# A change to a kernel

A Trainium2 kernel in Tile. Each change is traced through the code before it is run; then its result is given, and at the end why.

## The inputs

From the reference program:

~~~python
D_MODEL = 1024
BATCH = 1
SEQ = 256
DEPTH = 1
MEM_LEN = 256
SSD_HEADS = 16
SSD_HEAD_DIM = 64
SSD_INNER = SSD_HEADS * SSD_HEAD_DIM
SSD_GROUPS = 4
SSD_STATE = 128
SSD_CONV = 4
SSD_CHUNK = 128
SSD_XBC = SSD_INNER + 2 * SSD_GROUPS * SSD_STATE
ATT_HEADS = 16
ATT_HEAD_DIM = 64
ATT_WIDTH = ATT_HEADS * ATT_HEAD_DIM
KV_RANK = 256
IDX_HEADS = 16
IDX_DIM = 64
TOPK_MAX = 256
Q_BLOCK = 128
MEM_HEADS = 4
MEM_HEAD_DIM = D_MODEL // MEM_HEADS
D_FF = 2816
ALPHA = (2.0 * DEPTH) ** 0.25
BETA = (8.0 * DEPTH) ** -0.25
LN_EPS = 1e-5
RMS_EPS = 1e-6
IN_SPLITS = (D_MODEL, D_MODEL, SSD_INNER, SSD_XBC, SSD_HEADS,
             ATT_WIDTH, KV_RANK, IDX_HEADS * IDX_DIM, IDX_DIM, IDX_HEADS)
D_IN = 2 * D_MODEL + SSD_INNER + SSD_XBC + SSD_HEADS + ATT_WIDTH + KV_RANK + IDX_HEADS * IDX_DIM + IDX_DIM + IDX_HEADS
_first_inputs = first_inputs
_narrow_inputs = first_inputs
DEPTH_2 = 2
CHUNK = 64
N_A_LAYERS = DEPTH_2 // 2
N_B_LAYERS = DEPTH_2 - N_A_LAYERS
TOP_K = 2
def setup_inputs(seed=0):
    out = dict(first_inputs(seed))
    for name, value in second_inputs(seed + 1).items():
        if name != "x":
            out[name + "_2"] = value
    for name, value in third_inputs(seed + 2).items():
        if name != "x":
            out[name + "_3"] = value
    return out
def setup_inputs(seed=0):
    import zlib
    import numpy as np
    out = dict(_drawn_inputs(seed))
    spreads = {}
    factors = {'q_norm_a_3': 8.0,
     'k_norm_a_3': 8.0,
     'q_norm_b_3': 8.0,
     'k_norm_cmp_3': 8.0,
     'k_norm_sel_3': 8.0,
     'k_norm_win_3': 8.0,
     'cmp_pos_k_3': 8.0,
     'cmp_pos_v_3': 6.624}
    for name, (base, spread) in spreads.items():
        noise = np.random.default_rng([zlib.crc32(name.encode()), seed]).standard_normal(out[name].shape)
        drawn = base * np.exp(spread * noise) if base else spread * noise
        out[name] = jnp.asarray(drawn.astype(out[name].dtype))
    for name, factor in factors.items():
        out[name] = (out[name] * factor).astype(out[name].dtype)
    return out
~~~

## The kernel

This version passes the check below. Parts that the changes do not touch are left out, as marked.

~~~python
import math
from contextlib import ExitStack
from functools import partial
import numpy as np
import concourse.bass as bass
import concourse.tile as tile
from concourse import mybir
F32 = mybir.dt.float32
F32R = mybir.dt.float32r
I32 = mybir.dt.int32
U8 = mybir.dt.uint8
AF = mybir.ActivationFunctionType
OP = mybir.AluOpType
# ... lines 14 to 18 left out
class K:
    def __init__(self, tc, ctx, inp):
        self.tc, self.nc, self.inp = tc, tc.nc, inp
        pool = lambda name, bufs, **kw: ctx.enter_context(tc.tile_pool(name=name, bufs=bufs, **kw))
        self.raw = pool("raw", 4)
        self.wh = pool("wh", 4)
        self.wl = pool("wl", 4)
        self.big = pool("big", 12)
        self.work = pool("work", 1)
        self.small = pool("small", 3)
        self.const = pool("const", 1)
        self.mm = pool("mm", 3, space=PSUM)
        self.ps = pool("ps", 5, space=PSUM)
        self.consts = {}
        self.mark = None
        self.pend = []
    def const_in(self, name, queue=None):
        if name not in self.consts:
            src = self.inp["c_" + name]
            t = self.const.tile(list(src.shape), F32, name="c_" + name)
            if queue is not None:
                queue.dma_start(t, src)
            else:
                self.load(t, src)
            self.consts[name] = t
        return self.consts[name]
    def u8(self, dtype=F32, name="u8"):
        return self.big.tile([128, 2048], dtype, name=name, tag="u8")
    def act8(self, dtype=F32, name="u8"):
        return self.u8(dtype, name).rearrange("p (c t) -> p c t", c=8)
    def operand(self, name="u8", c=8):
        return self.u8(F32R, name).rearrange("p (t c n) -> p t c n", c=c, n=128)
    def tok(self, name="u8"):
        return self.u8(F32, name).rearrange("p (t d) -> p t d", t=2)
    def w(self, kb, shape=None, dtype=F32, name="w"):
        t = self.work.tile([128, 256 * kb], dtype, name=name, tag=f"w{kb}", bufs={1: 7, 2: 4, 4: 5}[kb])
        if shape is None or len(shape) == 1:
            return t if shape is None else t[:, :shape[0]]
        names = "abcd"[:len(shape)]
        return t[:, :int(np.prod(shape))].rearrange(f"p ({' '.join(names)}) -> p {' '.join(names)}", **dict(zip(names, shape)))
    def bcast(self, src, n, name):
        t = self.w(1 if n <= 256 else 4, [n], F32, name)
        self.load(t, bass.AP(tensor=src.tensor, offset=src.offset, ap=[[0, 128], [1, n]]))
# ... lines 62 to 68 left out
    def split(self, H, L, src):
        self.nc.scalar.copy(H, src)
        self.nc.vector.tensor_tensor(L, src, H, op=OP.subtract)
    def weights(self, w, k0, g, cols):
        segs = cols if isinstance(cols, list) else [cols]
        n = sum(m for _, m in segs)
        raw = self.raw.tile([128, 2048], F32, name="wr")
        rv = raw[:, :g * n].rearrange("p (g n) -> p g n", g=g)
        o = 0
        for c0, m in segs:
            if callable(w):
                self.mark = w(rv[:, :, o:o + m], k0, g, c0, m)
            else:
                src = w[k0 * 128:(k0 + g) * 128, c0:c0 + m].rearrange("(g p) n -> p g n", p=128)
# ... lines 83 to 86 left out
        for j in range(0, g, per):
            m = min(per, g - j)
            H = self.wh.tile([128, 1024], F32R, name="wh")
            L = self.wl.tile([128, 1024], F32R, name="wl")
# ... lines 91 to 94 left out
        todo, self.pend = self.pend, []
# ... lines 96 to 99 left out
        self.pend = [f for f in [f() for f in todo] if callable(f)]
# ... lines 101 to 103 left out
    def linear(self, xs, w, cols, evac, tiles=2, rows=128):
        nc = self.nc
        kn = len(xs)
        for blk in cols:
            segs = blk if isinstance(blk, list) else [blk]
            n = sum(m for _, m in segs)
            sub = [(c, min(512, n - c)) for c in range(0, n, 512)]
            acc = [[self.mm.tile([128, 512], F32, name="mm") for _ in sub] for _ in range(tiles)]
            step = 8 if n <= 256 else min(4, 2048 // n)
            group = 8 if tiles == 2 else step
            starts = [0] + list(range(kn % group or group, kn, group))
            for k0, k1 in zip(starts, starts[1:] + [kn]):
                g = k1 - k0
                ws = []
                for j in range(0, g, step):
                    ws += self.weights(w, k0 + j, min(step, g - j), blk)
                for t in range(tiles):
                    for j in range(g):
                        h, l = (v[:, t, :rows] for v in xs[k0 + j])
                        first, last = k0 + j == 0, k0 + j == kn - 1
                        wh, wl = ws[j]
                        for i, (c, m) in enumerate(sub):
                            p = acc[t][i][:rows, :m]
                            nc.tensor.matmul(p, h, wh[:, c:c + m], start=first, stop=False)
                            nc.tensor.matmul(p, h, wl[:, c:c + m], start=False, stop=False)
                        for i, (c, m) in enumerate(sub):
                            nc.tensor.matmul(acc[t][i][:rows, :m], l, wh[:, c:c + m], start=False, stop=last)
            col = lambda i: segs[i][0] if len(segs) == len(sub) else segs[0][0] + sub[i][0]
            self.evacuate([partial(evac, t, col(i), sub[i][1], acc[t][i][:rows, :sub[i][1]]) for t in range(tiles) for i in range(len(sub))])
    def linear_t(self, xs, w, cols, evac, pairs=False):
        nc = self.nc
        kn = len(xs)
        for blk in cols:
            c0, n = self.extent(blk)
            m = n // 128
            acc = [self.mm.tile([128, 2, 256], F32, name="mm") for _ in range((m + 1) // 2)]
            for k0 in range(0, kn, 4):
                g = min(4, kn - k0)
                ws = self.weights(w, k0, g, blk)
                for i in range(m):
                    s = slice(i * 128, i * 128 + 128)
                    o = acc[i // 2][:, i % 2].rearrange("p (t n) -> p t n", t=2)
                    for j in range(g):
                        h, l = xs[k0 + j]
                        k = k0 + j
                        wh, wl = ws[j]
                        first = k == 0 and i % 2 == 0
# ... lines 151 to 160 left out
    def transpose_split(self, src, t, out, c0, n, pool=None):
        nc = self.nc
        ident = self.const_in("ident")
        for c in range(0, n, 4):
            m = min(4, n - c)
            p = (pool or self.ps).tile([128, 4, 128], F32, name="ps" if pool is None else "mm")
            for j in range(m):
                nc.tensor.transpose(p[:, j], src[:, (c + j) * 128:(c + j + 1) * 128], ident)
            a = c0 + c
            H, L = out
            self.split(H[:, t, a:a + m], L[:, t, a:a + m], p[:, :m])
# ... lines 172 to 190 left out
    def setup(self):
        ident = self.const_in("ident", self.nc.scalar)
        self.mask = self.const.tile([128, 128], F32R, name="mask")
        self.nc.vector.tensor_scalar(self.mask, ident, NEG, None, op0=OP.mult)
        self.mhalf = self.const.tile([128, 1], F32, name="mhalf")
        self.nc.gpsimd.memset(self.mhalf, -0.5)
        one = self.const.tile([128, 1], F32, name="ones")
        self.nc.gpsimd.memset(one, 1.0)
        self.ones = one.to_broadcast([128, 128])
        self.nc.scalar.copy(self.small.tile([128, 1], F32, name="first"), one)
# ... lines 201 to 216 left out
    def residual_norm(self, x, alpha, eps, gb, out):
        nc = self.nc
        st = {}
        def evac(t, c0, n, p):
            if t not in st:
                st[t] = (self.w(4, name="res"), self.small.tile([128, 2, 6], F32, name="bn"))
            r, s = st[t]
            nc.vector.scalar_tensor_tensor(r[:, c0:c0 + n], x[:, t, c0:c0 + n], alpha, p, op0=OP.mult, op1=OP.add)
            nc.vector.bn_stats(s[:, c0 // 512], r[:, c0:c0 + n])
            if c0 + n == D:
                self.normalize(r, s, eps, gb, out[:, t])
        return evac
    def ffn(self, xs, w_in, w_out, hidden, make):
        nc = self.nc
        n = hidden // 128
        tiles = [(self.operand("hh"), self.operand("hl")) for _ in range((n + 7) // 8)]
        for c0 in range(0, hidden, 512):
            w = min(512, hidden - c0)
            sg = self.w(4, [2, 512], name="sg")
            def gate(t, c, m, p):
# ... lines 237 to 243 left out
            if c0 == 0:
                evac = make()
        self.linear(self.pairs(tiles, n), w_out, [(0, 512), (512, 512)], evac)
    def load_rows(self, src, kb, name):
        t = self.w(kb, list(src.shape[1:]), F32, name)
        self.load(t, src)
        return t
# ... lines 251 to 264 left out
    def sigmoid(self, out, x, half=0.5):
# ... lines 266 to 287 left out
def attend64(k, t, q, key, addend, value, finish, more=None):
    nc = k.nc
    ident = k.const_in("ident")
# ... lines 291 to 293 left out
    po = k.ps.tile([128, 8, 64], F32, name="ps")
    for q4 in range(0, 8, 4):
        pp = [k.ps.tile([128, 2, 256], F32, name="ps") for _ in range(2)]
# ... lines 297 to 310 left out
        pt = k.w(4, [4, 2, 128], F32, "pt")
        for s in range(nk):
            tp = k.ps.tile([128, 4, 128], F32, name="ps")
# ... lines 314 to 316 left out
        for i in range(4):
            h = q4 + i
            for s in range(nk):
                nc.tensor.matmul(po[:, h], pt[:, i, s], value(h, s), start=(h == 0 and s == 0), stop=(s == nk - 1),
                                 skip_group_check=True)
# ... lines 322 to 324 left out
def dsa(k, xs, sm, w_in, kv_norm_w, w_uk, w_uv):
    nc = k.nc
    ident = k.const_in("ident")
# ... lines 328 to 339 left out
            p = k.ps.tile([128, 4, 128], F32, name="ps")
# ... lines 341 to 346 left out
    for t in range(2):
        c = sm[:, t, 16:272]
        junk = k.w(1, name="junk")
        ss = k.small.tile([128, 1], F32, name="ss")
        nc.vector.scalar_tensor_tensor(junk, c, 1.0, c, op0=OP.mult, op1=OP.mult, accum_out=ss)
# ... lines 352 to 358 left out
        p = k.ps.tile([128, 2, 256], F32, name="ps")
# ... lines 360 to 369 left out
    def load_uv(dst, k0, g, c0, n):
        h0, nh = c0 // 64, n // 64
        for i in range(g):
            src = w_uv[h0:h0 + nh, (k0 + i) * 128:(k0 + i) * 128 + 128].rearrange("h p d -> p h d")
# ... lines 374 to 380 left out
    for t in range(2):
        ns = 128 * t + 128
        ts = slice(t * 128, t * 128 + 128)
        acc = k.w(1, name="acc")
        for q4 in range(0, 16, 4):
            for odd in range(2):
                p = k.ps.tile([128, 2, 256], F32, name="ps")
# ... lines 388 to 428 left out
    p = k.ps.tile([128, 512], F32, name="ps")
    nc.tensor.transpose(p[:, :80], rows[:80], k.const_in("ident")[:80, :80])
# ... lines 431 to 433 left out
def ssd_conv(k, xs, w_in, cw, xc, half):
    nc = k.nc
    def evac(c0, p):
        c = (c0 - 3072) // 128
        o = xc[half][:, c % 8]
        tap = lambda j: cw[:, 16 * j + c:16 * j + c + 1]
        nc.scalar.activation(o, p, AF.Identity, bias=cw[:, 64 + c:65 + c], scale=tap(3))
        for d in (1, 2, 3):
            nc.vector.scalar_tensor_tensor(o[:, d:], p[:, :256 - d], tap(3 - d), o[:, d:], op0=OP.mult, op1=OP.add)
        k.silu(o, o, 256)
    k.linear_t(xs, w_in, blocks(3072 + half * 1024, 4096 + half * 1024), evac)
def ssd(k, sm, xc, sz, dt_bias, a_log, d_skip, norm_w):
    nc = k.nc
    ident, tri = k.const_in("ident"), k.const_in("tri")
    small = lambda name, shape=(2, 16): k.small.tile([128] + list(shape), F32, name=name, bufs=1)
    dtb, al, ds = small("dtb", (16,)), small("al", (16,)), small("ds", (16,))
    for t, src in ((dtb, dt_bias), (al, a_log), (ds, d_skip)):
        k.load(t, bass.AP(tensor=src.tensor, offset=src.offset, ap=[[0, 128], [1, 16]]))
    raw = small("raw")
# ... lines 453 to 458 left out
    p = k.ps.tile([128, 512], F32, name="ps")
# ... lines 460 to 474 left out
            p = k.ps.tile([128, 4, 128], F32, name="ps")
# ... lines 476 to 489 left out
    p = k.ps.tile([128, 4, 128], F32, name="ps")
# ... lines 491 to 493 left out
    for g in range(0, 4, 2):
        p = k.ps.tile([128, 2, 256], F32, name="ps")
        for i in range(2):
            nc.tensor.matmul(p[:, i], bt[:, g + i], xde[:, 4 * (g + i):4 * (g + i) + 4], start=(i == 0), stop=True,
                             skip_group_check=True)
        nc.any.tensor_copy(st[:, g:g + 2], p)
    for t in range(2):
        ts = slice(t * 128, t * 128 + 128)
        p = k.ps.tile([128, 4, 128], F32, name="ps")
# ... lines 503 to 506 left out
        for g in range(4):
            p = k.ps.tile([128, 4, 128], F32, name="ps")
            for i in range(4):
                h = 4 * g + i
                nc.tensor.matmul(p[:, i], a[:, t, h:h + 1].to_broadcast([128, 128]), tri, start=(i == 0), stop=True,
                                 skip_group_check=True)
# ... lines 513 to 518 left out
            p = k.ps.tile([128, 2, 256], F32, name="ps")
            for i in range(4):
                h = 4 * g + i
                nc.tensor.matmul(p[:, 0, i * 64:i * 64 + 64], m[:, i], xdt[:, t, h * 64:h * 64 + 64], start=(i == 0), stop=True,
                                 skip_group_check=True)
            nc.vector.tensor_tensor(yo, yo, p[:, 0], op=OP.add)
            if t:
                p = k.ps.tile([128, 2, 256], F32, name="ps")
# ... lines 527 to 532 left out
    for t in range(2):
        ss = k.small.tile([128, 4], F32, name="ss4")
        rs = k.small.tile([128, 4], F32, name="rs4")
        for g in range(4):
            o = slice(g * 256, g * 256 + 256)
            nc.vector.tensor_tensor(y[:, t, o], y[:, t, o], sz[:, t, o], op=OP.mult)
            junk = k.w(1, name="junk")
# ... lines 540 to 553 left out
def memory_xattn(k, xs, kt, v, w_mq, w_mo, evac, values):
# ... lines 555 to 561 left out
            p = k.ps.tile([128, 2, 256], F32, name="ps")
# ... lines 563 to 570 left out
    ident = k.const_in("ident")
    sums, pes, pts = ([None] * 4 for _ in range(3))
# ... lines 573 to 579 left out
    def turn(n):
        p = k.ps.tile([128, 2, 2, 128], F32, name="ps")
        for i in range(2):
            for s in range(2):
                nc.tensor.transpose(p[:, i, s], pes[n][:, i, s * 128:s * 128 + 128], ident)
        pts[n] = k.w(4, [2, 2, 128], F32, "pt2")
        nc.any.tensor_copy(pts[n], p)
    def out(n):
        t, h = n // 2, n % 2 * 2
        p = k.mm.tile([128, 2, 256], F32, name="mm")
# ... lines 590 to 608 left out
def hybrid_layer(k, x, a):
# ... lines 610 to 618 left out
    w_in = w("w_in")
# ... lines 620 to 635 left out
    def gated(g):
        def evac(t, c, n, p):
            nc.vector.tensor_tensor(g[:, t, c:c + n], g[:, t, c:c + n], p, op=OP.mult)
# ... lines 639 to 658 left out
def retention(k, xs, w_in, w_out, evac):
# ... lines 660 to 663 left out
    def rotate(out):
        def evac(c, p):
            c = c // 128 % 8
            u, w = k.w(2, [2, 256], F32, "rc"), k.w(2, [2, 256], F32, "rs")
            nc.vector.tensor_tensor(u, p, cos[:, None, :].to_broadcast([128, 2, 256]), op=OP.mult)
            nc.vector.tensor_tensor(w, p, sin[:, None, :].to_broadcast([128, 2, 256]), op=OP.mult)
            nc.vector.tensor_tensor(out[:, c], u[:, 0], w[:, 1], op=OP.subtract)
            nc.vector.tensor_tensor(out[:, c + 1], w[:, 0], u[:, 1], op=OP.add)
# ... lines 672 to 676 left out
    k.linear_t(xs, w_in, blocks(0, 1024), rotate(q), pairs=True)
    k.linear_t(xs, w_in, blocks(1024, 2048), rotate(kk), pairs=True)
    st = k.u8(F32, "rst")[:, :1536].rearrange("p (h n) -> p h n", h=4)
    for h in range(4):
        p = k.ps.tile([128, 512], F32, name="ps")
# ... lines 682 to 688 left out
    def gated(t, c, n, g):
        h = (c - 4096) // 512
        sg = k.w(2, [512], F32, "rg")
        nc.scalar.activation(sg, g, AF.Silu)
        p = k.ps.tile([128, 512], F32, name="ps")
        o = slice(h % 2 * 512, h % 2 * 512 + 512)
# ... lines 695 to 700 left out
        nc.vector.bn_stats(s, p)
# ... lines 702 to 705 left out
        nc.vector.tensor_tensor(y, y, sg, op=OP.mult)
        return lambda: k.transpose_split(y, t, ys[h // 2], h % 2 * 4, 4)
    k.linear(xs, w_in, blocks(4096, 6144), gated)
    k.flush()
    k.linear(k.pairs(ys, 16), w_out, blocks(0, 1024), evac)
def stick_breaking(k, xs, w_kv, w_q, w_out, evac):
    nc = k.nc
    rtri, sneg = (k.load_rows(k.inp["c_" + n], 1, n) for n in ("nrtri", "sneg"))
    spos = k.const_in("spos")
    kt, qt, v = k.act8(F32, "sk"), k.act8(F32, "sq"), k.tok("sv")
    values = lambda c0, c1: k.linear(xs, w_kv, blocks(c0, c1), lambda t, c, n, p: nc.scalar.copy(v[:, t, c - 1024:c - 1024 + n], p))
    values(1024, 1536)
    k.linear_t(xs, w_kv, blocks(0, 1024), lambda c, p: nc.scalar.copy(kt[:, c // 128], p))
# ... lines 719 to 724 left out
    ys = [(k.operand("yh"), k.operand("yl"))]
    s0, s1 = slice(0, 128), slice(128, 256)
    es = [k.u8(F32, "sbe")[:, :4 * 384].rearrange("p (h n) -> p h n", n=384) for _ in range(4)]
    for h in range(16):
        o = slice(64 * (h % 2), 64 * (h % 2) + 64)
        c = h // 2
        p = k.ps.tile([128, 512], F32, name="ps")
        nc.tensor.matmul(p[:, 0:128], kt[o, c, s0], qt[o, c, s1], start=True, stop=True, skip_group_check=True)
        nc.tensor.matmul(p[:, 128:256], kt[o, c, s0], qt[o, c, s0], start=False, stop=True, skip_group_check=True)
        nc.tensor.matmul(p[:, 256:384], kt[o, c, s1], qt[o, c, s1], start=False, stop=True, skip_group_check=True)
# ... lines 735 to 739 left out
        nc.vector.scalar_tensor_tensor(a, z, 0.0, a, op0=OP.max, op1=OP.add)
        d = a[:, 128:384].rearrange("p (m n) -> p m n", m=2)
        nc.vector.tensor_tensor(d, d, spos[:, None, :].to_broadcast([128, 2, 128]), op=OP.mult)
        nc.tensor.matmul(z, rtri, a, start=False, stop=False, skip_group_check=True)
        nc.tensor.matmul(p[:, 0:128], k.nones, a[:, 256:384], start=False, stop=True, skip_group_check=True)
        e = es[h // 4][:, h % 4]
        nc.vector.tensor_tensor(e[:, 128:384].rearrange("p (m n) -> p m n", m=2), p[:, 128:384].rearrange("p (m n) -> p m n", m=2),
                                sneg[:, None, :].to_broadcast([128, 2, 128]), op=OP.add)
        nc.scalar.activation(e[:, 0:128], p[:, 0:128], AF.Exp)
        nc.scalar.activation(e[:, 128:384], e[:, 128:384], AF.Exp)
    values(1536, 2048)
    for h0 in range(0, 16, 4):
        po = k.ps.tile([128, 2, 256], F32, name="ps")
        for h in range(h0, h0 + 4):
            o = slice(64 * (h % 2), 64 * (h % 2) + 64)
            e = es[h // 4][:, h % 4]
            po_h = po[o, (h - h0) // 2]
            hv = slice(h * 64, h * 64 + 64)
            nc.tensor.matmul(po_h[:, s0], v[:, 0, hv], e[:, 128:256], start=(h - h0 < 2), stop=True, skip_group_check=True)
            nc.tensor.matmul(po_h[:, s1], v[:, 0, hv], e[:, 0:128], start=False, stop=False, skip_group_check=True)
            nc.tensor.matmul(po_h[:, s1], v[:, 1, hv], e[:, 256:384], start=False, stop=True, skip_group_check=True)
# ... lines 761 to 793 stand in the diff
    wr = k.w(1, [8, 8], F32, "wr")
    k.load(wr, w_router.rearrange("(c p) e -> p c e", p=128))
    wrh, wrl = k.w(1, [8, 8], F32R, "wrh"), k.w(1, [8, 8], F32R, "wrl")
    k.split(wrh, wrl, wr)
    p = k.ps.tile([128, 512], F32, name="ps")
    pt = p[:8, :256].rearrange("p (t n) -> p t n", t=2)
    for c in range(8):
        h, l = xs[c]
        nc.tensor.matmul(pt, wrh[:, c], h, start=(c == 0), stop=False)
        nc.tensor.matmul(pt, wrl[:, c], h, start=False, stop=False)
        nc.tensor.matmul(pt, wrh[:, c], l, start=False, stop=(c == 7))
    lt = k.w(1, name="lt")
    nc.scalar.copy(lt[:8], p[:8, :256])
    p = k.ps.tile([128, 2, 8], F32, name="ps")
    for t in range(2):
        nc.tensor.transpose(p[:, t], lt[:8, t * 128:t * 128 + 128], ident[:8, :8])
    lg = small("lg")
    nc.vector.tensor_copy(lg, p)
    sel, gate = small("sel"), small("gate")
    a, b = k.w(1, [2, 8, 8], F32, "cmp"), k.w(1, [2, 8, 8], F32, "cmp")
    others = lg[:, :, None, :].to_broadcast([128, 2, 8, 8])
    own = lg[:, :, :, None].to_broadcast([128, 2, 8, 8])
    nc.vector.tensor_tensor(a, others, own, op=OP.is_gt)
    nc.vector.tensor_tensor(b, others, own, op=OP.is_equal)
    nc.vector.tensor_tensor(b, b, low.rearrange("p (a b) -> p a b", a=8)[:, None].to_broadcast([128, 2, 8, 8]), op=OP.mult)
    nc.vector.tensor_tensor(a, a, b, op=OP.add)
    nc.vector.tensor_reduce(sel, a, axis=AX.X, op=OP.add)
    nc.vector.tensor_scalar(sel, sel, 2.0, None, op0=OP.is_lt)
    mx, ss = small("rmx", (2,)), small("rsum", (2,))
    nc.vector.tensor_reduce(mx, lg, axis=AX.X, op=OP.max)
    nc.vector.tensor_tensor(gate, lg, mx[:, :, None].to_broadcast([128, 2, 8]), op=OP.subtract)
    nc.scalar.activation(gate, gate, AF.Exp)
    nc.vector.tensor_tensor(gate, gate, sel, op=OP.mult)
    nc.vector.tensor_reduce(ss, gate, axis=AX.X, op=OP.add)
    nc.vector.reciprocal(ss, ss)
    nc.vector.tensor_tensor(gate, gate, ss[:, :, None].to_broadcast([128, 2, 8]), op=OP.mult)
    p = k.ps.tile([128, 512], F32, name="ps")
    nc.tensor.matmul(p[:, 0:16], tri, sel.rearrange("p t e -> p (t e)"), start=True, stop=True, skip_group_check=True)
    nc.tensor.matmul(p[:, 8:16], k.ones, sel[:, 0], start=False, stop=True, skip_group_check=True)
    nc.tensor.matmul(p[:, 16:32], k.ones, sel.rearrange("p t e -> p (t e)"), start=False, stop=True, skip_group_check=True)
    slot = small("slot")
    nc.vector.scalar_tensor_tensor(slot, sel, -1e4, p[:, 0:16].rearrange("p (t e) -> p t e", t=2), op0=OP.mult, op1=OP.add)
    nc.vector.tensor_scalar(slot, slot, 9999.0, None, op0=OP.add)
    cnt, cnt1 = small("cnt", (8,)), small("cnt1", (8,))
    nc.vector.tensor_copy(cnt1, p[:, 16:24])
# ... lines 839 to 869 stand in the diff
            sg = k.w(4, [2, 512], F32, "sg")
            parts = [k.w(4, [2, 512], F32R, n) for n in ("dh", "dl")]
            def gate(t, c, m, p):
                nc.scalar.activation(sg[:, t], p, AF.Silu)
            def up(t, c, m, p):
                nc.vector.tensor_tensor(sg[:, t], sg[:, t], p, op=OP.mult)
# ... lines 876 to 927 stand in the diff
    nc = k.nc
    w = lambda n: a[n + "_2"]
    alpha = 4.0 ** 0.25
    norm = lambda n, i: k.layer_norm_params(w(n + "_g")[i], w(n + "_b")[i])
    x1 = k.tok("x1")
    retention(k, k.split_tokens(x), w("ret_w_in")[0], w("ret_w_out")[0], k.residual_norm(x, alpha, 1e-5, norm("ln_mix", 0), x1))
    x2 = k.tok("x2")
    k.ffn(k.split_tokens(x1), w("ffn_w_in")[0], w("ffn_w_out")[0], 2816,
          lambda: k.residual_norm(x1, alpha, 1e-5, norm("ln_ffn", 0), x2))
    x3 = k.tok("x3")
    stick_breaking(k, k.split_tokens(x2), w("sb_w_kv"), w("sb_w_q")[0], w("sb_w_out")[0],
                   k.residual_norm(x2, alpha, 1e-5, norm("ln_mix", 1), x3))
    y = k.tok("moe_y")
    for t in range(2):
        nc.scalar.mul(y[:, t], x3[:, t], alpha)
    later = []
    stats = moe(k, x3, k.split_tokens(x3), w("moe_w_router")[0], w("moe_w_in")[0], w("moe_w_out")[0], y,
        lambda: later.extend((norm("ln_ffn", 1), third_params(k, a))))
# ... lines 946 to 948 left out
    for t in range(2):
        k.normalize(y[:, t], stats[:, t], 1e-5, gb, x4[:, t])
        each(t)
    return x4, params, entry
def bias_rows(k, rel_bias):
# ... lines 954 to 958 left out
    k.load(hot[:33], k.inp["c_buckets"])
    p = k.ps.tile([128, 512], F32, name="ps")
# ... lines 961 to 964 left out
    nc.scalar.dma_start(dram.rearrange("p h n -> h p n"), row[:16, None, :].to_broadcast([16, 128, 384]))
    return dram
def windows(k, kv2, pc):
# ... lines 968 to 970 left out
    for m in range(16):
        nc.vector.tensor_scalar(win[:, m, :, :15], kv2[:, :, 2 * m:2 * m + 225:16], pc[:, m:m + 1], None, op0=OP.add)
    parts = k.w(4, [2, 16, 32], F32R, "wins")
    k.split(parts[:, 0], parts[:, 1], win.rearrange("p m g c -> p m (g c)"))
    return [(parts[:, 0, m:m + 1], parts[:, 1, m:m + 1]) for m in range(16)]
def compress(k, xs, w1, w2):
    nc = k.nc
    hid = k.w(1, name="hid")
    k.linear(xs, w1, [(0, 256)], lambda t, c, n, p: nc.scalar.activation(hid[:32], p, AF.Gelu_apprx_tanh), tiles=1, rows=32)
    ht = k.small.tile([128, 2, 32], F32, name="ht")
    p = k.ps.tile([128, 2, 32], F32, name="ps")
    for c in range(2):
        nc.tensor.transpose(p[:, c], hid[:32, c * 128:c * 128 + 128], k.const_in("ident")[:32, :32])
# ... lines 984 to 987 left out
def third_params(k, a):
# ... lines 989 to 991 left out
    for i, n in enumerate(("q_norm_a", "k_norm_a", "q_norm_b", "k_norm_sel", "k_norm_win")):
        k.load(gr[i:i + 1], bass.AP(tensor=w(n).tensor, offset=w(n).offset, ap=[[0, 1], [0, 2], [1, 64]]))
    p = k.ps.tile([128, 512], F32, name="ps")
    nc.tensor.transpose(p[:, :5], gr[:5].rearrange("p a b -> p (a b)"), k.const_in("ident")[:5, :5])
# ... lines 996 to 1000 left out
    for n in ("cmp_pos_k", "cmp_pos_v"):
        pr = k.w(1, [128], F32, "pr")
        k.load(pr[:16], w(n).rearrange("(m l) d -> m (l d)", l=2))
        p = k.ps.tile([128, 512], F32, name="ps")
        nc.tensor.transpose(p[:, :16], pr[:16], k.const_in("ident")[:16, :16])
        pos.append(k.small.tile([128, 16], F32, name=n, bufs=1))
        nc.vector.tensor_copy(pos[-1], p[:, :16])
    return k.bcast(w("norm_w"), D, "nw"), gains, pos
def third_entry(k, x, nw):
    nc = k.nc
    h = k.tok("h")
    parts = (k.operand("xh"), k.operand("xl"))
    ss, rs, half = (k.small.tile([128, 2], F32, name=n, bufs=1) for n in ("xss", "xrs", "xhalf"))
# ... lines 1014 to 1020 left out
def third_block(k, x, a, rows, params, entry, out):
    nc = k.nc
    w = lambda n: a[n + "_3"][0]
    ident = k.const_in("ident")
    w_in = w("w_in")
# ... lines 1026 to 1035 left out
        p = k.ps.tile([128, 4, 128], F32, name="ps")
# ... lines 1037 to 1040 left out
    def normed(dst, gain):
        def evac(t, c, m, p):
            n = k.w(2, [512], F32, "hn")
            nc.scalar.activation(n, p, AF.Copy, scale=rms[t])
            rs = inv_norm(t, p, 8)
            def rest():
                v = n.rearrange("p (h d) -> p h d", d=64)
                nc.vector.tensor_tensor(v, v, rs[:, :, None].to_broadcast([128, 8, 64]), op=OP.mult)
                to_features(n, dst, t, gain)
            return rest
# ... lines 1051 to 1055 left out
    def twice(t, p, o, dst, gain=None):
# ... lines 1057 to 1065 left out
            q = k.ps.tile([128, 2, 128], F32, name="ps")
# ... lines 1067 to 1092 left out
    p = k.ps.tile([128, 512], F32, name="ps")
# ... lines 1094 to 1096 left out
    k.load(gc, bass.AP(tensor=w("k_norm_cmp").tensor, offset=w("k_norm_cmp").offset, ap=[[0, 128], [1, 64]]))
# ... lines 1098 to 1104 left out
    p = k.ps.tile([128, 512], F32, name="ps")
# ... lines 1106 to 1115 left out
    for g in range(2):
        p = k.ps.tile([128, 64], F32, name="ps")
        for i in range(4):
            for c in range(2):
                nc.tensor.matmul(p[32 * i:32 * i + 16], ht[:, c, 16 * g:16 * g + 16], w2[:, c], start=(c == 0), stop=(c == 1),
                                 tile_position=(0, 32 * i))
# ... lines 1122 to 1127 left out
    for t in range(2):
        ts = slice(t * 128, t * 128 + 128)
        yb = y[:, t, 512:1024].rearrange("p (h d) -> p h d", h=8)
        gate = gb[:, t].rearrange("p (h c) -> p h c", c=3)
        pp = [k.ps.tile([128, 4, 16], F32, name="ps") for _ in range(2)]
# ... lines 1133 to 1137 left out
        ok = valid[:, t * 32:t * 32 + 15][:, None, :].to_broadcast([128, 8, 15])
        no = valid[:, t * 32 + 16:t * 32 + 31][:, None, :].to_broadcast([128, 4, 15])
        sc = pc[:, :, :15]
        for i in range(2):
            nc.vector.tensor_tensor(pc[:, i::2, :15], pp[i][:, :, :15], no, op=OP.add)
        mx = k.small.tile([128, 8], F32, name="mx8")
        nc.vector.tensor_reduce(mx, sc, axis=AX.X, op=OP.max)
        nc.vector.tensor_tensor(sc, sc, mx[:, :, None].to_broadcast([128, 8, 15]), op=OP.subtract)
        nc.scalar.activation(sc, sc, AF.Exp)
        sums = k.small.tile([128, 8], F32, name="sums")
        nc.vector.tensor_reduce(sums, sc, axis=AX.X, op=OP.add)
        nc.vector.reciprocal(sums, sums)
        nc.vector.tensor_tensor(sums, sums, gate[:, :, 0], op=OP.mult)
        nc.vector.tensor_tensor(sc, sc, ok, op=OP.mult)
        p = k.ps.tile([128, 2, 128], F32, name="ps")
        for g in range(2):
            nc.tensor.transpose(p[:, g], pc[:, 4 * g:4 * g + 4].rearrange("p a b -> p (a b)"), ident)
        pt = k.w(1, [2, 128], F32, "pct")
        nc.vector.tensor_copy(pt, p)
        p = k.ps.tile([128, 2, 256], F32, name="ps")
        for g in range(2):
            nc.tensor.matmul(p[:, g], pt[:, g], vb[:, g].rearrange("p a b -> p (a b)"), start=(g == 0), stop=True, skip_group_check=True)
        nc.vector.tensor_tensor(yb, p.rearrange("p g (h d) -> p (g h) d", d=64), sums[:, :, None].to_broadcast([128, 8, 64]), op=OP.mult)
    for t in range(2):
# ... lines 1162 to 1164 left out
        gate = gb[:, t].rearrange("p (h c) -> p h c", c=3)
        add = lambda j: lambda h: bias[j][:, h, 256 - ns:]
        def finish_a(po, ri):
            nc.vector.tensor_tensor(ya, po, ri[:, :, None].to_broadcast([128, 8, 64]), op=OP.mult)
        def finish_b(c):
            def finish(po, ri):
                nc.vector.tensor_tensor(ri, ri, gate[:, :, c], op=OP.mult)
                u = k.w(2, [8, 64], F32, "ob")
                nc.vector.tensor_tensor(u, po, ri[:, :, None].to_broadcast([128, 8, 64]), op=OP.mult)
                nc.vector.tensor_tensor(yb, yb, u, op=OP.add)
            return finish
        half = lambda h_: slice(64 * (h_ % 2), 64 * (h_ % 2) + 64)
        attend64(k, t, qka[:, 0:4], lambda h_: qka[half(h_), 4 + h_ // 2], add(0), lambda h_, s: vt[:, s, h_ * 64:h_ * 64 + 64], finish_a)
        for c in (1, 2):
            attend64(k, t, qkb[:, 0:4], lambda h_: qkb[half(h_), 2 + 2 * c + h_ // 4], add(1),
                     lambda h_, s: vt[:, s, 384 + 128 * c + h_ // 4 * 64:384 + 128 * c + h_ // 4 * 64 + 64], finish_b(c))
    k.linear(xs, w_in, [(3352, 512)], lambda t, c, n, p: k.silu(zs[:, t, 512:1024], p, 512, rms[t], hrms[t]))
    gm = [k.tok("gm") for _ in range(2)]
    k.linear(xs, w_in, blocks(3864, 5912), lambda t, c, n, p: k.sigmoid(gm[(c - 3864) // 1024][:, t, (c - 3864) % 1024:(c - 3864) % 1024 + n], p, hrms[t]))
# ... lines 1184 to 1186 left out
    def gated(g):
        def evac(t, c, n, p):
            nc.vector.tensor_tensor(g[:, t, c:c + n], g[:, t, c:c + n], p, op=OP.mult)
        return evac
    k.linear(ys[:4], w("w_branch_a"), blocks(0, 1024), gated(gm[0]))
    k.linear(ys[4:], w("w_branch_b"), blocks(0, 1024), gated(gm[1]))
    for t in range(2):
        nc.vector.tensor_tensor(gm[0][:, t], gm[0][:, t], gm[1][:, t], op=OP.add)
    def last(t, c, n, p):
        o = k.w(2, [512], F32, "out")
        nc.vector.tensor_tensor(o[:, :n], x[:, t, c:c + n], p, op=OP.add)
        nc.sync.dma_start(out[t * 128:t * 128 + 128, c:c + n], o[:, :n])
    k.linear(k.split_tokens(gm[0]), w("w_out"), blocks(0, 1024), last)
def constants():
    i = np.arange(128)
    p = i[:, None]
    j = np.arange(256)[None, :]
    c = {
# ... lines 1205 to 1211 stand in the diff
        "nrtri": -1.0 * (p >= i[None, :]),
        "sneg": np.where(p < i[None, :], 0.0, NEG),
        "spos": p < i[None, :],
    }
    d = 255 - np.arange(384)
    n = np.maximum(d, 0)
    large = 16 + (np.log(np.maximum(n, 16).astype(np.float32) / np.float32(16)) / np.float32(math.log(64.0)) * np.float32(16)).astype(np.int32)
    bucket = np.where(n < 16, n, np.minimum(large, 31))
    c["buckets"] = np.concatenate([(bucket[None, :] == np.arange(32)[:, None]) & (d >= 0)[None, :], np.where(d >= 0, 0.0, NEG)[None, :]])
    inv = (1.0 / (np.float32(10000.0) ** (np.arange(0, 256, 2, dtype=np.float32) / np.float32(256)))).astype(np.float32)
    ang = (np.arange(256, dtype=np.float32)[None, :] * inv[:, None]).astype(np.float32)
    c["cos"], c["sin"] = np.cos(ang), np.sin(ang)
    m, n = np.arange(256)[:, None], np.arange(256)[None, :]
    seen = n // 64 >= m // 64
    lg = np.log(1.0 - 2.0 ** (-5.0 - np.arange(4)))[:, None, None]
    dec = np.exp(lg * np.abs(n - m)) * seen / 16.0
    c["decay"] = np.concatenate([dec[:, :128], dec[:, 128:, 128:]], axis=2).transpose(1, 0, 2)
    return {n: np.ascontiguousarray(v, dtype=np.float32) for n, v in c.items()}
_INS = """x mem ffn1_w_in ffn1_w_out ln1_g ln1_b w_in conv_w conv_b dt_bias a_log d_skip ssd_norm_w kv_norm_w w_uk w_uv
w_proj_ssd w_proj_att w_out ln2_g ln2_b w_mq w_mkv w_mo ln3_g ln3_b ffn2_w_in ffn2_w_out ln4_g ln4_b ret_w_in_2 ret_w_out_2
sb_w_kv_2 sb_w_q_2 sb_w_out_2 ln_mix_g_2 ln_mix_b_2 ln_ffn_g_2 ln_ffn_b_2 ffn_w_in_2 ffn_w_out_2 moe_w_router_2 moe_w_in_2
moe_w_out_2 norm_w_3 w_in_3 q_norm_a_3 k_norm_a_3 q_norm_b_3 k_norm_cmp_3 k_norm_sel_3 k_norm_win_3 cmp_pos_k_3 cmp_w1_k_3
cmp_w2_k_3 cmp_pos_v_3 cmp_w1_v_3 cmp_w2_v_3 rel_bias_3 w_branch_a_3 w_branch_b_3 w_out_3""".split()
# ... lines 1235 to 1245 left out
def kernel(**inputs):
# ... lines 1247 to 1249 left out
    arrays = {n: np.ascontiguousarray(inputs[n]) for n in _INS}
# ... lines 1251 to 1257 left out
~~~

## The check

Each version is built for the chip and then run in the instruction-level simulator with its race detector on. The run must end, and the outputs must be finite and agree with the reference within bounds. A version can fail by a data race, a semaphore race, a deadlock, NaN or inf, wrong values, a read of memory that it has not written, or a refusal by the build. The simulator fills memory that was never written with NaN and refuses most reads of bytes that still belong to an earlier tile. Tile gives a tile its slot at its first write; tiles of one tag take their slots in the order in which the code first writes them, while other ready work may be reordered; a deadlock over slots is found when the kernel is built.

## Change 1, to the kernel above

~~~diff
--- before.py
+++ after.py
@@ -761,33 +761,76 @@
         c = slice(h0 // 2, h0 // 2 + 2)
         k.split(ys[0][0][:, :, c], ys[0][1][:, :, c], po.rearrange("p c (t n) -> p t c n", t=2))
     k.linear(k.pairs(ys, 8), w_out, blocks(0, 1024), evac)
-def expert(k, xg, w_in, w_out, hidden, evac, first=None, midway=None):
-    nc = k.nc
+CAP = 96
+def expert(k, xg, o, w_in, w_out, hidden, evac, first=None, midway=None):
+    nc = k.nc
+    ident = k.const_in("ident")
+    groups = CAP // 32
     n = hidden // 128
-    hs = []
-    for i in range(0, n, 16):
-        hs.append(tuple(k.operand(m, 16) for m in ("eh", "el")))
+    hs = [k.u8(F32, "eh")[:, :16 * CAP].rearrange("p (c t) -> p c t", c=16) for _ in range(2)]
+    half = 12 if first else 16
+    hidden_units = lambda c, m=1: hs[c >= half][:, c - half * (c >= half):c - half * (c >= half) + m]
     if first:
-        first(hs[0])
-    for c0 in range(512 if first else 0, hidden, 512):
-        sg = k.w(2, [512], F32, "esg")
-        def gate_up(t, c, m, p):
-            if c < hidden:
-                nc.scalar.activation(sg, p, AF.Silu)
-            else:
-                nc.vector.tensor_tensor(sg, sg, p, op=OP.mult)
-                a = c0 // 128
-                k.transpose_split(sg, 0, hs[a // 16], a % 16, 4)
-        k.linear(xg, w_in, [[(c0, 512), (hidden + c0, 512)]], gate_up, tiles=1)
-        if midway and c0 == 512:
+        first(hidden_units(0, 4))
+    banks = [0]
+    def accumulators():
+        banks[0] += 1
+        if banks[0] % 2:
+            return [k.mm.tile([128, 512], F32, name="mm") for _ in range(groups)]
+        return [k.ps.tile([128, 512], F32, name="ps") for _ in range(groups)]
+    def turn(g, h, c0, sub):
+        m = sub // 128
+        p = k.ps.tile([128, m, 64], F32, name="ps")
+        for c in range(m):
+            nc.tensor.transpose(p[:, c], h[0:64, c * 128:c * 128 + 128], ident[0:64, 0:64])
+        dst = hidden_units(c0 // 128, 2 * m)[:, :, g * 32:g * 32 + 32].rearrange("p (s c) t -> p c s t", s=2)
+        nc.vector.tensor_copy(dst, p.rearrange("p c (s t) -> p c s t", s=2))
+    pend = []
+    starts = list(range(512 if first else 0, hidden, 1024))
+    for c0 in starts:
+        w = min(1024, hidden - c0)
+        sub = w // 2
+        acc = accumulators()
+        for c in range(8):
+            raw = k.raw.tile([128, 2048], F32, name="wr")[:, :2 * w].rearrange("p (g n) -> p g n", g=2)
+            src = w_in[c * 128:c * 128 + 128].rearrange("p (g n) -> p g n", g=2)[:, :, c0:c0 + w]
+            k.mark = nc.sync.dma_start(raw, src)
+            for g in range(groups):
+                for j in range(4):
+                    nc.tensor.matmul(acc[g][32 * j:32 * j + 32, :sub], xg[:, c, o + 32 * g:o + 32 * g + 32],
+                                     raw[:, j // 2, j % 2 * sub:j % 2 * sub + sub], start=(c == 0), stop=(c == 7),
+                                     tile_position=(0, 32 * j), skip_group_check=True)
+            if c == 3:
+                for f in pend:
+                    f()
+                pend = []
+        for g in range(groups):
+            h = k.wl.tile([128, 1024], F32, name="wl")[:, :512]
+            nc.scalar.activation(h[64:128, :sub], acc[g][0:64, :sub], AF.Silu)
+            nc.vector.tensor_tensor(h[0:64, :sub], h[64:128, :sub], acc[g][64:128, :sub], op=OP.mult)
+            pend.append(partial(turn, g, h, c0, sub))
+        if midway and c0 == starts[1]:
             midway()
-    k.linear([tuple(v[:, :, c % 16] for v in hs[c // 16]) for c in range(n)], w_out, [(0, 512), (512, 512)],
-             lambda t, c, m, p: evac(c, m, p), tiles=1)
+    acc = accumulators()
+    for i in range(0, n, 2):
+        raw = k.raw.tile([128, 2048], F32, name="wr").rearrange("p (g n) -> p g n", g=2)
+        k.mark = nc.sync.dma_start(raw, w_out[i * 128:i * 128 + 256].rearrange("(g p) n -> p g n", p=128))
+        for g in range(groups):
+            for j in range(4):
+                c = i + j // 2
+                nc.tensor.matmul(acc[g][32 * j:32 * j + 32], hidden_units(c)[:, 0, 32 * g:32 * g + 32],
+                                 raw[:, j // 2, j % 2 * 512:j % 2 * 512 + 512], start=(i == 0), stop=(i == n - 2),
+                                 tile_position=(0, 32 * j), skip_group_check=True)
+        if i == 6:
+            for f in pend:
+                f()
+    for g in range(groups):
+        evac(g, acc[g])
 def moe(k, x, xs, w_router, w_in, w_out, y, before_rest):
     nc = k.nc
     tc = k.tc
     ident, tri = k.const_in("ident"), k.const_in("tri")
-    iota = k.load_rows(k.inp["c_iota"], 1, "iota")
+    iota = k.load_rows(k.inp["c_iota"], 2, "iota")
     low = k.load_rows(k.inp["c_low"], 1, "low")
     hidden = w_out.shape[1]
     small = lambda name, shape=(2, 8), dtype=F32: k.small.tile([128] + list(shape), dtype, name=name, bufs=1)
@@ -839,31 +882,32 @@
     nc.vector.tensor_tensor(cnt, cnt1, p[:, 24:32], op=OP.add)
     over = small("over", (1,))
     nc.vector.tensor_reduce(over, cnt, axis=AX.X, op=OP.max)
-    more = small("more", (1,), I32)
-    nc.vector.tensor_scalar(more, over, 128.5, 8.0, op0=OP.is_gt, op1=OP.mult)
+    more = small("more", (2,), I32)
+    for i in range(2):
+        nc.vector.tensor_scalar(more[:, i:i + 1], over, CAP * (i + 1) + 0.5, 8.0, op0=OP.is_gt, op1=OP.mult)
     xt = [k.u8(F32R, n).rearrange("p (t d) -> p t d", t=2) for n in ("xth", "xtl")]
     for t in range(2):
         k.split(xt[0][:, t], xt[1][:, t], x[:, t])
     def pick(P, o, col, off):
         for t in range(2):
-            nc.vector.tensor_scalar(P[:, t, o:o + 128], iota[:, off:off + 128], col(t), None, op0=OP.is_equal)
+            nc.vector.tensor_scalar(P[:, t, o:o + CAP], iota[:, off:off + CAP], col(t), None, op0=OP.is_equal)
     def gather(P, n):
-        xg = [k.act8(F32R, m) for m in ("xgh", "xgl")]
-        for c in range(8):
+        xg = k.u8(F32, "xg")[:, :8 * n].rearrange("p (c n) -> p c n", c=8)
+        for c in range(0, 8, 2):
             p = k.ps.tile([128, 2, 256], F32, name="ps")
-            for i in range(2):
-                for t in range(2):
-                    nc.tensor.matmul(p[:, i, :n], xt[i][:, t, c * 128:c * 128 + 128], P[:, t, :n],
-                                     start=(i == 0 and t == 0), stop=(t == 1), skip_group_check=True)
-            nc.scalar.copy(xg[0][:, c, :n], p[:, 0, :n])
-            nc.vector.tensor_copy(xg[1][:, c, :n], p[:, 1, :n])
+            for j in range(2):
+                for i in range(2):
+                    for t in range(2):
+                        nc.tensor.matmul(p[:, j, :n], xt[i][:, t, (c + j) * 128:(c + j) * 128 + 128], P[:, t, :n],
+                                         start=(i + j + t == 0), stop=(i + t == 2), skip_group_check=True)
+            nc.scalar.copy(xg[:, c:c + 2], p[:, :, :n])
         return xg
     def back(P, o):
         pt = k.w(1, [2, 128], F32R, "pback")
         p = k.ps.tile([128, 2, 128], F32, name="ps")
         for t in range(2):
-            nc.tensor.transpose(p[:, t], P[:, t, o:o + 128].bitcast(F32), ident)
-        nc.any.tensor_copy(pt, p)
+            nc.tensor.transpose(p[:CAP, t], P[:, t, o:o + CAP].bitcast(F32), ident)
+        nc.any.tensor_copy(pt[:CAP], p[:CAP])
         return pt
     def dense(P, w):
         def first(h):
@@ -876,52 +920,63 @@
                 k.split(parts[0][:, t], parts[1][:, t], sg[:, t])
             k.linear(xs, w, [(0, 512)], gate)
             k.linear(xs, w, [(hidden, 512)], up)
-            for i in range(2):
-                p = k.ps.tile([128, 4, 128], F32, name="ps")
-                for c in range(4):
+            p = k.ps.tile([128, 4, CAP], F32, name="ps")
+            for c in range(4):
+                for i in range(2):
                     for t in range(2):
-                        nc.tensor.matmul(p[:, c], parts[i][:, t, c * 128:c * 128 + 128], P[:, t, 0:128],
-                                         start=(c == 0 and t == 0), stop=(t == 1), skip_group_check=True)
-                (nc.vector.tensor_copy if i else nc.scalar.copy)(h[i][:, 0, 0:4], p)
+                        nc.tensor.matmul(p[:, c], parts[i][:, t, c * 128:c * 128 + 128], P[:, t, 0:CAP],
+                                         start=(c + i + t == 0), stop=(i + t == 2), skip_group_check=True)
+            nc.scalar.copy(h[:, 0:4], p)
         return first
     stats = small("mstats", (2, 2, 6))
     def run(xg, o, wi, wo, pt, g, last, first=None, midway=None):
-        def evac(c, m, p):
-            f = k.w(4, [2, 512], F32R, "f")
-            k.split(f[:, 0], f[:, 1], p)
+        made = []
+        def evac(i, p):
+            if not made:
+                made.append(k.w(4, [2, 512], F32, "res"))
+            res = made[0]
+            odd = k.wh.tile([128, 1024], F32, name="wh")[:, :512]
+            nc.scalar.copy(odd[:64], p[64:128])
+            for c in range(2):
+                nc.vector.tensor_tensor(res[32 * i:32 * i + 32, c], odd[32 * c:32 * c + 32], p[32 * c:32 * c + 32], op=OP.add)
+        expert(k, xg, o, wi, wo, hidden, evac, first, midway)
+        f = [k.w(4, [2, 512], F32R, m) for m in ("fh", "fl")]
+        k.split(f[0][:CAP], f[1][:CAP], made[0][:CAP])
+        for c in range(2):
             for t in range(2):
                 q = k.ps.tile([128, 512], F32, name="ps")
                 for i in range(2):
-                    nc.tensor.matmul(q, pt[:, t], f[:, i], start=(i == 0), stop=(i == 1))
-                nc.vector.scalar_tensor_tensor(y[:, t, c:c + m], q, g(t), y[:, t, c:c + m], op0=OP.mult, op1=OP.add)
+                    nc.tensor.matmul(q, pt[:CAP, t], f[i][:CAP, c], start=(i == 0), stop=(i == 1))
+                o = slice(c * 512, c * 512 + 512)
+                nc.vector.scalar_tensor_tensor(y[:, t, o], q, g(t), y[:, t, o], op0=OP.mult, op1=OP.add)
                 if last:
-                    nc.vector.bn_stats(stats[:, t, c // 512], y[:, t, c:c + m])
-        expert(k, [tuple(v[:, c:c + 1, o:o + 128] for v in xg) for c in range(8)], wi, wo, hidden, evac, first, midway)
+                    nc.vector.bn_stats(stats[:, t, c], y[:, t, o])
     def pair(e0):
-        P = k.w(2, [2, 256], F32R, "P")
+        P = k.w(2, [2, 2 * CAP], F32R, "P")
         for i in range(2):
-            pick(P, i * 128, lambda t: slot[:, t, e0 + i:e0 + i + 1], 0)
-        return P, gather(P, 256), [back(P, i * 128) for i in range(2)]
+            pick(P, i * CAP, lambda t: slot[:, t, e0 + i:e0 + i + 1], 0)
+        return P, gather(P, 2 * CAP), [back(P, i * CAP) for i in range(2)]
     pairs = [pair(0)]
     for e in range(8):
         P, xg, pts = pairs[-1]
         i = e % 2
-        run(xg, i * 128, w_in[e], w_out[e], pts[i], lambda t: gate[:, t, e:e + 1], e == 7, None if e else dense(P, w_in[e]),
+        run(xg, i * CAP, w_in[e], w_out[e], pts[i], lambda t: gate[:, t, e:e + 1], e == 7, None if e else dense(P, w_in[e]),
             (lambda: pairs.append(pair(e + 1))) if i and e < 7 else None)
     before_rest()
-    k.mark = None
-    n = nc.values_load(more[0:1, 0:1], min_val=0, max_val=8)
-    with tc.For_i(0, n, 1) as e:
-        one = k.small.tile([128, 8], F32, name="one")
-        nc.sync.dma_start(one, k.inp["c_ident"][bass.ds(e, 1), 0:8].to_broadcast([128, 8]))
-        col, junk = k.small.tile([128, 2, 2], F32, name="ecol"), k.small.tile([128, 8], F32, name="ejunk")
-        for t in range(2):
-            for i, m in enumerate((slot, gate)):
-                nc.vector.scalar_tensor_tensor(junk, m[:, t], 1.0, one, op0=OP.mult, op1=OP.mult, accum_out=col[:, t, i:i + 1])
-        P = k.w(2, [2, 256], F32R, "P")
-        pick(P, 0, lambda t: col[:, t, 0:1], 128)
-        run(gather(P, 128), 0, w_in[bass.ds(e, 1)].rearrange("e d h -> (e d) h"), w_out[bass.ds(e, 1)].rearrange("e d h -> (e d) h"),
-            back(P, 0), lambda t: col[:, t, 1:2], True)
+    for r in range(2):
+        k.mark = None
+        n = nc.values_load(more[0:1, r:r + 1], min_val=0, max_val=8)
+        with tc.For_i(0, n, 1) as e:
+            one = k.small.tile([128, 8], F32, name="one")
+            nc.sync.dma_start(one, k.inp["c_ident"][bass.ds(e, 1), 0:8].to_broadcast([128, 8]))
+            col, junk = k.small.tile([128, 2, 2], F32, name="ecol"), k.small.tile([128, 8], F32, name="ejunk")
+            for t in range(2):
+                for i, m in enumerate((slot, gate)):
+                    nc.vector.scalar_tensor_tensor(junk, m[:, t], 1.0, one, op0=OP.mult, op1=OP.mult, accum_out=col[:, t, i:i + 1])
+            P = k.w(2, [2, 2 * CAP], F32R, "P")
+            pick(P, 0, lambda t: col[:, t, 0:1], CAP * (r + 1))
+            run(gather(P, CAP), 0, w_in[bass.ds(e, 1)].rearrange("e d h -> (e d) h"), w_out[bass.ds(e, 1)].rearrange("e d h -> (e d) h"),
+                back(P, 0), lambda t: col[:, t, 1:2], True)
     k.mark = None
     return stats
 def second_block(k, x, a):
@@ -1205,7 +1260,7 @@
         "ident": np.eye(128),
         "tri": p <= i[None, :],
         "alibi": (j - p - 128.0)[:, None, :] * (2.0 ** (-8.0 * (np.arange(16) + 1) / 16))[None, :, None],
-        "iota": np.tile(j, (128, 1)),
+        "iota": np.tile(np.arange(288)[None, :], (128, 1)),
         "cvalid": np.concatenate([np.concatenate([ok, np.zeros((128, 1)), np.where(ok > 0, 0.0, NEG), np.zeros((128, 1))], axis=1)
                                   for ok in (((np.arange(15)[None, :] * 16 + 31) <= p + 128 * t) * 1.0 for t in range(2))], axis=1),
         "low": np.tile((np.arange(8)[None, :] < np.arange(8)[:, None]).reshape(1, 64), (128, 1)),
~~~

### Trace

**1. Hunks in order.**
- `expert`: gains `CAP = 96` and `o`. Its hidden buffers become two F32 `u8` tiles. Accumulators alternate between 3 `mm` and 3 `ps` banks. Weights go unsplit through `raw`, `h` uses tag `wl`, and `turn` transposes into `ps`.
- `iota`: moves from tag `w1` to `w2`, 288 columns.
- `more`: two flags. `pick` and `back` use 96 columns; `xg` becomes one F32 `u8` tile.
- `dense`: one `ps` tile of [128,4,96].
- `run`: new `res`, `fh`, `fl` in tag `w4`, and `odd` in tag `wh`.
- `pair`: `P` is [2,192] in `w2`. The overflow loop runs twice, offsets 96 and 192.
- Constant `iota`: 288 wide.

**2. Hidden index map.** `hidden` comes from `w_out.shape[1]`, whose number is not printed. At n=28 with `first`, the starts are 512, 1536, 2560 and `half` is 12. Chunks 4..11 go to hs[0]; 12..19 and 20..27 go to hs[1] at 0..7 and 8..15. Without `first`, starts 0, 1024, 2048, 3072 with `half` 16 give 0..15 and 16..27, the last with w=512, sub=256, m=2. No slice crosses a tile, and 16·96 = 1536 fits 2048.

**3. First product.** For j=0..3, `acc[g][32*j:32*j+32, :sub]` receives gate low half, gate high half, up low half, up high half. Each j starts with `start=(c == 0)` in its own quadrant. Does one start wipe another's sum? The Trainium skill's PSUM page says the clear covers the bank × the quadrants written, so four quadrants are independent. All four share one row tile (K=128), so the row-tile collision rule is not touched. N is at most 512 fp32, one bank.

**4. Evacuation.** `h[64:128, :sub]` gets Silu of `acc[g][0:64]`. The VectorE product then reads `h[64:128]` and `acc[g][64:128]`, one SBUF and one PSUM input, and writes `h[0:64]`. Every transposed element of `h[0:64]` is written. In `turn`, partition s*32+t is token t of column half s, and the rearrange to `(s c)` places it at chunk c0/128 + s*m + c. That is the right chunk.

**5. Delayed turns.** Block 0's three turns run at c == 3 of block 1, block 1's in block 2, and the last block's at i == 6 of the second product. With n=28 the last block holds chunks 24..27 (20..27 with `first`), read at i ≥ 20. They are written before being read. Three `wl` tiles stay live and three of four slots hold them; the turns release them before the next three are written.

**6. `ps` slots.** With `ps` accumulators, 3 of 5 banks are held while three turn tiles pass through the other 2. Would the third turn wait on an accumulator? Freed slots are reused rather than taken in a strict ring. `midway()` comes after block 1's evacuation operations, which need no further `ps` slot. This closes.

**7. Second product.** Quadrants are even chunk columns 0–511, even 512–1023, odd 0–511, odd 512–1023. `odd[:64]` copies `p[64:128]`, and for c=0,1 the add pairs `odd[32*c:...]` with `p[32*c:...]`. Both inputs start at the same quadrant. `res` rows 0..95 are filled for i=0,1,2, and `split` reads `[:CAP]`. Nothing unwritten is read.

**8. Gather, dense, back.** In `gather` the only start is i+j+t==0. The j=1 columns have clear bits and overwrite first, then add the low part. Two columns of 256 fill one bank. `dense` uses 4·96·4 = 1536 bytes. `back` writes and reads rows :96 only. In the loop, `P` columns 0..95 are written and `gather(P, 96)` reads those. `pick` at offsets 96 and 192 ends at 192 and 288, inside `iota`. Thresholds 96.5 and 192.5 match, and 288 covers 256 tokens.

**9. `w2` and `u8`.** `w2` has 4 slots: `iota`, the current `P` and the next `P` make 3. `u8` falls against the old count, because `el` and `xgl` are gone. Both close.

**10. `w4` inside the eight static experts.** `w` gives `w4` five slots. `dense` uses `sg`, `dh`, `dl`; these are released by its products. Then `run` has `made[0]` ("res"), `fh`, `fl`. `k.split(f[0][:CAP], f[1][:CAP], made[0][:CAP])` copies res into fh, then writes fl from res and fh. All three are live when fl is first written. Three of five fit here.

**11. `w4` in the overflow loops.** `before_rest()` is called before them and runs `later.extend((norm("ln_ffn", 1), third_params(k, a)))`. `third_params` ends in `k.bcast(w("norm_w"), D, "nw")`, and `bcast` does `t = self.w(1 if n <= 256 else 4, [n], F32, name)`. With D = 1024 that is one `w4` slot, read later by the third entry. `norm` calls `layer_norm_params` on two 1024-wide vectors. Its body is left out. The values are used as `gb` in `k.normalize(y[:, t], stats[:, t], 1e-5, gb, x4[:, t])`, after `moe` returns. If each vector takes the `bcast` helper, which is the one printed route for such a vector, they hold two more `w4` slots.

**12. Adding them.** Resident across the loop: gain, offset, `nw` = 3. The loop body is built whether or not it runs. `res` takes slot 4 and `fh` slot 5. `fl` needs a sixth. Which release could come first? `res` is released only after the subtraction that writes `fl`. `fh` is read by that same subtraction and by later matmuls. The three parameters are read only after the loops. No slot can come free.

The old loop had one `[2, 512]` `f` per evacuation, holding both halves. It needed 2 slots: 3 + 2 = 5 fitted exactly. The new total is 3 + 3 = 6 against `{1: 7, 2: 4, 4: 5}`. Without the elided two, the count would be 4 and would fit, so the finding depends on that helper's placement.

**13. Remaining places.** Statistics: with `last` true both c and t are rewritten after each y update, so loop runs refresh them. `o` is reassigned only after `expert` has used it. The second `values_load` reads `more[0:1, 1:2]`, written by the second `tensor_scalar`. Nothing found.

**14. Weighing.** Indices, quadrant starts and values hold. The one fault found is the `w4` demand in the overflow loops: three parameters held beyond the loops plus `res`, `fh`, `fl` for five slots. It would be met at build time, on every schedule, as a slot deadlock. The remaining doubt is the unprinted `layer_norm_params`. The forecast is a deadlock found when the kernel is built.

Verdict before the run: it deadlocks (chance of passing: 33 in 100).

### Result

The version deadlocked.

~~~text
DeadlockException: Deadlock detected!
Tile res_18995 (needed by I-18163, BassTileLoopBlock from kernel.py::969) is waiting for a slot of tag 'w4' of pool 'work' (bufs=5); only 3 of that tag's slots are held (by ln_b_18121, ln_g_18119, nw_18147), but this control-flow block can't start until as many are free as its body uses.
If the tiles on a line above must be live at the same time, raise bufs= for their tag or give some of them another tag.
  line 1309, in kernel: with tile.TileContext(nc) as tc:
~~~

## Trying a fix

Step 12 found this: the held ln_g_18119, ln_b_18121 and nw_18147 leave two of bufs=5, while the loop body writes res_18995, fh and fl. Moving fh and fl to the existing wh and wl slots leaves res alone in w4.

~~~diff
--- before.py
+++ after.py
@@ -941,5 +941,5 @@
                 nc.vector.tensor_tensor(res[32 * i:32 * i + 32, c], odd[32 * c:32 * c + 32], p[32 * c:32 * c + 32], op=OP.add)
         expert(k, xg, o, wi, wo, hidden, evac, first, midway)
-        f = [k.w(4, [2, 512], F32R, m) for m in ("fh", "fl")]
+        f = [v.tile([128, 1024], F32R, name=m).rearrange("p (c n) -> p c n", c=2) for v, m in ((k.wh, "wh"), (k.wl, "wl"))]
         k.split(f[0][:CAP], f[1][:CAP], made[0][:CAP])
         for c in range(2):
~~~

The loop body needs one w4 slot beside three held ones. Each wh or wl tile already holds 1024 columns, so space does not grow. The last h tiles are turned before fl is written, and odd is read before fh, so four slots each suffice. The remaining risk is a hidden second fault: another tag at the loop, such as w2 with iota, or the quadrant arithmetic, which has not yet run. Chance of passing: 73 in 100.

The patched version passed the check.

The pass confirms that one `w4` tile in the loop body fits beside the three held. It does not show how often either overflow loop ran, and the patched version was not run on a chip. The patch cures the fault. `fh` now shares four slots with `odd`, and `fl` with `h`.

## Why change 1 failed

The rule comes from the message: a control-flow block starts only when as many slots are free as its body uses. `k.split(f[0][:CAP], f[1][:CAP], made[0][:CAP])` keeps three tiles live at once, and nothing inside the loop frees a slot held across it.

The earlier `run` put both parts in one `f` tile per evacuation, two per expert, which the free pair covered. The static experts come before `before_rest()`, so they never met the shortage.

On a chip. The build stops while the instructions are being ordered, so no program exists and nothing reaches a chip.

The trace in hindsight. Steps 11 and 12 decided it. Step 12 is false in one detail: "`res` takes slot 4 and `fh` slot 5". In the message `res` itself waits, because the whole block waits for its full count. Step 11 rested on the left-out body of `layer_norm_params`; the tiles that the message lists as held settle that doubt. The trace named no second fault, and the patched version showed none. The value and index steps were not run in the failing version; the pass of the patched version bears out their results outside the overflow loops, whose bodies it may not have entered.

To carry over. When a change adds tiles of a shared tag inside a control-flow block such as a `tc.For_i` body, or keeps more of them across it, add the slots that the body uses to the tiles of that tag kept across the block, including those made by a callback such as `before_rest`, and compare the sum with `bufs`. The unrolled uses of the same helper may fit only because they come earlier.
